# A change to a kernel

A Trainium2 kernel in raw Bass. Each change is traced through the code before it is run; then its result is given, and at the end why.

## The inputs

From the reference program:

~~~python
D_MODEL = 2048
BATCH = 1
SEQ = 256
DEPTH = 2
N_MIXERS = 2
N_SSD_LAYERS = (DEPTH + 1) // 2
N_DSA_LAYERS = DEPTH // 2
DN_ALPHA = (2.0 * DEPTH) ** 0.25
DN_BETA = (8.0 * DEPTH) ** -0.25
LN_EPS = 1e-5
RMS_EPS = 1e-6
SSD_EXPAND = 2
SSD_D_INNER = SSD_EXPAND * D_MODEL
SSD_HEAD_DIM = 64
SSD_N_HEADS = SSD_D_INNER // SSD_HEAD_DIM
SSD_N_GROUPS = 8
SSD_HEADS_PER_GROUP = SSD_N_HEADS // SSD_N_GROUPS
SSD_D_STATE = 128
SSD_D_CONV = 4
SSD_CHUNK = 256
SSD_CONV_DIM = SSD_D_INNER + 2 * SSD_N_GROUPS * SSD_D_STATE
SSD_IN_DIM = SSD_D_INNER + SSD_CONV_DIM + SSD_N_HEADS
SSD_NORM_GROUP = SSD_D_INNER // SSD_N_GROUPS
DSA_N_HEADS = 32
DSA_HEAD_DIM = 128
DSA_WIDTH = DSA_N_HEADS * DSA_HEAD_DIM
DSA_Q_RANK = 512
DSA_KV_RANK = 256
IDX_N_HEADS = 16
IDX_HEAD_DIM = 64
IDX_TOPK = 256
Q_BLOCK = 128
DSA_IN_DIM = DSA_Q_RANK + DSA_KV_RANK + IDX_HEAD_DIM + IDX_N_HEADS + DSA_WIDTH
CHUNK = 128
GMLP_EXPAND = 2
GMLP_WIDTH = GMLP_EXPAND * D_MODEL
GMLP_GROUPS = 16
def setup_inputs(seed=0):
    out = dict(first_inputs(seed))
    for name, value in second_inputs(seed + 1).items():
        if name != "x":
            out[name + "_2"] = value
    return out
def setup_inputs(seed=0):
    import zlib
    import numpy as np
    out = dict(_drawn_inputs(seed))
    spreads = {}
    factors = {'ssd_conv_b': 4.812,
     'ssd_d_skip': 8.0,
     'ssd_norm_g': 6.341,
     'dsa_q_norm_g': 8.0,
     'dsa_kv_norm_g': 8.0,
     'norm_g_2': 3.431,
     'a_v_norm_g_2': 8.0,
     'final_g_2': 2.848}
    for name, (base, spread) in spreads.items():
        noise = np.random.default_rng([zlib.crc32(name.encode()), seed]).standard_normal(out[name].shape)
        drawn = base * np.exp(spread * noise) if base else spread * noise
        out[name] = __import__('jax').numpy.asarray(drawn.astype(out[name].dtype))
    for name, factor in factors.items():
        out[name] = (out[name] * factor).astype(out[name].dtype)
    return out
~~~

## The kernel

This version passes the check below. Parts that the changes do not touch are left out, as marked.

~~~python
import numpy as np
import concourse.bass as bass
from concourse import mybir
F = mybir.dt.float32
R = mybir.dt.float32r
ALU = mybir.AluOpType
ACT = mybir.ActivationFunctionType
AX = mybir.AxisListType
P = 128
T = 256
DM = 2048
NR = 4
UW = 1024
# ... lines 14 to 19 left out
STILL, MOVING = 128, 496
LINES = {"CQ": MOVING, "CK": MOVING, "Wx7": STILL}
# ... lines 22 to 28 stand in the diff
        self.blocks = {}
        ssd_in = A["ssd_w_in"][0]
        self.mat("bc", 0, ssd_in, DM, [(8192, 512, 0)], 512)
# ... lines 32 to 73 left out
        self.order = []
        for u in self.units:
            if u[0] not in self.order:
# ... lines 77 to 83 stand in the diff
        for k in range(0, nt, n):
            m = min(n, nt - k)
            made.append(len(self.units))
            src = [(0, m, width, o, cn, w[k * P:(k + m) * P, c0:c0 + cn].rearrange("(k p) n -> p k n", p=P))
# ... lines 88 to 92 left out
    def pair(self, a, b, n):
        ua, ub = self.blocks[a], self.blocks[b]
        first = ua[0]
# ... lines 96 to 98 left out
        la, lb = len(ua) - n, len(ub) - n
        self.blocks[a] = list(range(first, first + n)) + list(range(first + 2 * n, first + 2 * n + la))
        self.blocks[b] = list(range(first + n, first + 2 * n)) + [first + 2 * n + la + i for i in range(lb)]
    def slots(self):
        first = {b: us[0] for b, us in self.blocks.items()}
        last = {b: us[-1] for b, us in self.blocks.items()}
# ... lines 105 to 126 stand in the diff
def flat(ap):
    return ap.rearrange("p a n -> p (a n)")
def brc(ap, n):
    return ap.unsqueeze(1).to_broadcast([P, n, ap.shape[1]])
def build(nc, A, out):
    at, bank, shapes = {}, {}, {n: a.shape for n, a in A.items()}
# ... lines 133 to 137 left out
def program(nc, A, out, at, bank, counting):
    plan = Plan(A)
    units = plan.units
# ... lines 141 to 144 left out
    unit_done = signal("pe_units_done")
    pe_made = signal("pe_side_done")
    cast_done = signal("act_casts_done")
    act_made = signal("act_side_done")
    rest_done = signal("dve_rests_done")
    dve_made = signal("dve_side_done")
    pool_made = signal("pool_done")
# ... lines 152 to 155 left out
    def up(s, *event):
        s.n += 1
        note(s, event)
        return s.sem, 1
# ... lines 160 to 163 left out
    def here(s, *event):
        note(s, event)
    def on(*event):
        if counting:
            return unit_done.sem, 1
        name, n = at[event]
        return signals[name].sem, n
    top = [16512]
    def place(name, shape, dt=F, off=None, line=None):
        size = 4 * int(np.prod(shape[1:]))
        if off is None:
            off = (top[0] + 63) // 64 * 64 if line is None else top[0] + (line - top[0]) % 512
            top[0] = off + size
        return nc.alloc_sbuf_tensor_at(name, shape, dt, offset=off, align_bytes=4)
# ... lines 178 to 183 left out
    AA = place("AA", [P, 16, 2, T], R, line=MOVING)
    TB = place("TB", [P, 2])
# ... lines 186 to 190 left out
    eps6 = place("eps6", [P, 2])
    RSK = place("RSK", [P, T])
    CC = place("CC", [P, 4])
# ... lines 194 to 196 left out
    YY = place("YY", [P, 32, 2, T], R, line=MOVING)
    y_at = top[0] - 4 * 64 * T
    lead = (STILL - MOVING) % 512
    YS = place("YS", [P, 16, 2, T], R, y_at + lead)
# ... lines 201 to 204 left out
    VS = place("VS", [P, 4, P], F, y_at + 16384)
    s_at = (top[0] + 63) // 64 * 64
# ... lines 207 to 219 left out
        ("CB", [P, 384], F), ("RI", [P, T], F), ("dtT", [P, 2, 64], F), ("csT", [P, 2, 64], F)])
# ... lines 221 to 226 stand in the diff
        ("SC", [P, 384], F), ("MA", [P, 384], F), ("TRL", [P, 384], F), ("PXB", [P, 2, 384], F),
        ("PT", [P, 384], F), ("M8", [P, 2, 8], F), ("MXB", [P, 2, 8], F)])
    RQ = VVB[:, 1, :, 0:T]
    (RES4, V5, U5, Z5, WS, WM, WR, BS, VS5, VR, GB) = region([
# ... lines 231 to 236 stand in the diff
        ("Z7", [P, 4, T], F), ("O7", [P, 4, T], F), ("ZMB", [P, 2, 384], F), ("LSB", [P, 2, 384], F),
        ("SPB", [P, 2, 384], F), ("NM", [P, 384], F), ("Wx7", [P, 2 * UW], R), ("TG", [P, P], F),
# ... lines 239 to 242 left out
    KW = VVB[:, 0, 0, 0:T]
# ... lines 244 to 249 stand in the diff
    cs_d = nc.dram_tensor("cs_scratch", [64, T], F)
    h2_d = nc.dram_tensor("h2_scratch", [2, 4, P, 512], F)
    def pair_of(u):
# ... lines 253 to 258 stand in the diff
        k = 24 if s == "z1" else 28
        return WY[k][:, 0:UW], WY[k][:, UW:2 * UW]
# ... lines 261 to 273 left out
        done = 0
# ... lines 275 to 285 left out
    def vc(name, i):
        a, b = col[name, i]
        return VC[:, a, b:b + 1]
    def g_of(b):
        return flat(G[:, 2 * plan.half[b]:2 * plan.half[b] + 2, :])
    def done(b):
        return on("unit", plan.blocks[b][-1])
    def walk(unit, go):
        active = []
        def start(name, *args, late=0):
            if name in go:
                active.append([late, go[name](*args)])
        def tick():
            for t in list(active):
                if t[0]:
                    t[0] -= 1
                elif next(t[1], "end") == "end":
                    active.remove(t)
        def drain():
            while active:
                tick()
        def run(b, *tasks, to=None, since=0):
            us = plan.blocks[b][since:to]
            for u in us:
                unit(u)
                if u == plan.blocks[b][-1]:
                    for t in tasks:
                        if isinstance(t, dict):
                            start(*t["do"], late=t["late"])
# ... lines 315 to 320 stand in the diff
        tick()
        run(("bc", 0), ("conv_bc", 0))
        run(("dt", 0), ("dt_task",))
# ... lines 324 to 330 left out
        run(("o1", 0), since=14)
        drain()
        start("ln_first", 1)
# ... lines 334 to 347 stand in the diff
        tick()
        run(("ms", 0), ("ev_ms",))
        run(("gate", 0), ("ev_gate", 0))
# ... lines 351 to 361 left out
        drain()
        start("set4")
        tick()
# ... lines 365 to 380 stand in the diff
            run(("z5", j), later(3, "ev_z5", j))
        run(("o3", 0))
        drain()
# ... lines 384 to 418 left out
    def sync_program():
# ... lines 420 to 425 left out
        def fetch(u):
            s = u % NR
            if u >= NR:
                e.wait_ge(*on("rest", u - NR))
            for a0, nk, width, o, cn, src in units[u][3]:
# ... lines 431 to 438 stand in the diff
            x = A["x"][0].rearrange("(t p) n -> p t n", p=P)
            for i, (c, w) in enumerate(((0, 256), (256, 256), (512, 512), (1024, 512), (1536, 512))):
# ... lines 441 to 515 left out
        walk(unit, dict(turn_in=turn_in, dt_task=dt_task, ssd=ssd, ev_ms=ev_ms, mix_w=mix_w, turn_h=turn_h,
                        set8=set8, finish=finish))
    def tensor_program():
        e = nc.tensor
        ring, holder = [0, 1, 2, 3], {}
        def mm(o, l, r, start, stop):
            return e.matmul(o, l, r, start=start, stop=stop, skip_group_check=True)
        def take(*name):
# ... lines 524 to 528 left out
            bank[name] = b
            return b
# ... lines 531 to 543 stand in the diff
                if i == 0:
# ... lines 545 to 547 left out
                for h in range(4):
                    o = G[:, half + h // 2, (h % 2) * T:(h % 2 + 1) * T]
                    for c in range(2):
                        mm(o, wh[:, h, c, :], CK[:, c, 0, :], c == 0 and h % 2 == 0, False)
                        mm(o, wh[:, h, c, :], CK[:, c, 1, :], False, False)
                        last = mm(o, wl[:, h, c, :], CK[:, c, 0, :], False, c == 1)
# ... lines 554 to 567 left out
            X = {"q": CQ, "qi": CQ, "o1": YY, "o2": YY, "o3": YY, "o4": YS}.get(name, AA)
# ... lines 569 to 571 left out
            nk = units[us[-1]][1][-1] + 1
            for j, k in enumerate(kts):
                if name == "bc" and i == 0 and k % 2 == 0:
                    e.wait_ge(*on("xt", k))
                if name in ("q", "qi") and i == 0 and k == 0:
# ... lines 577 to 588 stand in the diff
                        mm(o, xh, wl[:, j, :], False, False)
# ... lines 590 to 601 stand in the diff
            e.wait_ge(*on("ident"))
            for k in range(0, 16, 2):
                b = take("xt", k)
                if k in (0, 2, 4, 8, 12):
                    e.wait_ge(*on("x", (0, 2, 4, 8, 12).index(k)))
                for i in range(2):
                    for t in range(2):
                        last = transpose(M[:, b, (2 * i + t) * P:(2 * i + t + 1) * P],
# ... lines 610 to 631 left out
        def ssd(g):
            XG = XGB[:, g % 2]
# ... lines 634 to 688 left out
        def ln_sums(s, i):
            RES = (RES2, RES4)[s - 1]
            SQ, SU = (SQ2, SU2) if s == 1 else (SQ4, VA[:, 3:5, :])
# ... lines 692 to 694 left out
            if i == 0:
                for q in range(2):
                    b = take("ln", s, q)
                    ring.remove(b)
            b1, b2 = bank["ln", s, 0], bank["ln", s, 1]
            e.wait_ge(*on("ln_sum", s, i))
# ... lines 701 to 713 stand in the diff
            yield from ln_sums(s, i)
        def ones_of(name, i, src, what, last):
            if name not in bank_held:
                b = take(name)
                ring.remove(b)
                bank_held[name] = b
            b = bank_held[name]
            e.wait_ge(*on(*what))
            ones_sum(M[:, b, 0:T], src, i == 0, last).then_inc(*up(pe_made, name + "_m", i))
            if last:
                ring.append(b)
# ... lines 725 to 769 left out
        def attend(j, c):
            QK, VV = QKB[:, j % 2], VVB[:, j % 2]
            PX, PT_ = PXB[:, c, :], PTB[c]
            for h in (c, c + 2):
# ... lines 774 to 792 left out
                mm(M[:, b, P:T], VV[:, 1, h * P:(h + 1) * P], PT_[:, T:384], False, True).then_inc(
                    *up(pe_made, "pv_m3", j, h))
            yield
        def set4():
            here(unit_done, "end3", "unit")
# ... lines 798 to 810 stand in the diff
        def mix_w(j):
# ... lines 812 to 890 left out
        def turn_h():
            for j in range(4):
                for t in range(2):
                    b = take("ht", j, t)
                    for f in range(4):
                        last = transpose(M[:, b, f * P:(f + 1) * P], RES4[:, 4 * j + f, t * P:(t + 1) * P],
                                         ident[:, :])
                    last.then_inc(*up(pe_made, "ht_t", j, t))
                    yield
        def set8():
            here(unit_done, "end7", "unit")
# ... lines 902 to 914 stand in the diff
                if plan.prior[v] is not None:
                    e.wait_ge(*on("unit", plan.prior[v]))
                elif plan.slot[v] in ("y1", "z1"):
                    e.wait_ge(*on("vc_t"))
                elif plan.slot[v] == "y3":
# ... lines 920 to 925 stand in the diff
                e.copy(wh[:, 0:n], RAW[:, v % NR, 0:n]).then_inc(*up(cast_done, "cast", v))
        def head(dst, src, *event):
            return e.copy(dst, src).then_inc(*up(act_made, *event))
        def y_head(j, src, event, Y=YY):
            e.copy(Y[:, 4 * j:4 * j + 4, 0, :], src).then_inc(*up(act_made, *event))
        def turn_in():
# ... lines 932 to 959 left out
        def ssd(g):
            XG = flat(XGB[:, g % 2])
# ... lines 962 to 1005 left out
        def ln_first(s):
# ... lines 1007 to 1010 left out
            e.activation(PV, M[:, bank.get(("pv", s), 0), 0:T], ACT.Copy, scale=1.0 / 512).then_inc(
# ... lines 1012 to 1015 left out
        def ln_square(s, i):
# ... lines 1017 to 1025 stand in the diff
            e.activation(flat(SQ[:, 0:n, :]), flat(RES[:, k0:k0 + n, :]), ACT.Square).then_inc(
                *up(act_made, *(("ln_s", s, i) if n == 4 else ("ln_sq", s, i))))
# ... lines 1028 to 1073 stand in the diff
        def ev_cq():
            yield
            e.wait_ge(*on("g_read", ("cq", 0)))
            e.activation(flat(QKB[:, 0, 1]), flat(QKB[:, 0, 0]), ACT.Square).then_inc(*up(act_made, "cq_s"))
# ... lines 1078 to 1080 left out
            e.activation(RQ[:, 0, :], M[:, bank.get(("cqs",), 0), 0:T], ACT.Sqrt, scale=1.0 / 512,
                         bias=eps6[:, 0:1]).then_inc(*up(act_made, "read", "cqs"))
# ... lines 1083 to 1149 left out
        def gated(j):
            yield
            e.wait_ge(*on("og", j))
            if j == 7:
                e.wait_ge(*on("unit", plan.slot_end["y3"]))
            y_head(j, OT[:, :, :], ("y_h2", j))
            yield
        def set4():
            here(act_made, "end3", "act")
            e.wait_ge(*on("end3", "dve"))
# ... lines 1160 to 1167 stand in the diff
            e.wait_ge(*on("r5_m", 3))
            e.activation(RSK[:, :], M[:, bank.get(("r5",), 0), 0:T], ACT.Sqrt, scale=1.0 / DM,
                         bias=eps6[:, 0:1]).then_inc(*up(act_made, "read", "r5"))
            yield
        def ev_v5(j):
# ... lines 1173 to 1270 left out
        def finish():
# ... lines 1272 to 1275 left out
            for q in range(2):
                o = OUT[:, 1, 1024 * q:1024 * q + 1024]
                if q == 0:
                    e.wait_ge(*on("fg", 4, 1))
# ... lines 1280 to 1294 stand in the diff
                e.tensor_tensor(wl[:, 0:n], RAW[:, v % NR, 0:n], wh[:, 0:n].bitcast(F), ALU.subtract).then_inc(
                    *up(rest_done, "rest", v))
        def rest(dst, src, head):
            return e.tensor_tensor(dst, src, head.bitcast(F), ALU.subtract)
# ... lines 1299 to 1301 left out
        def turn_in():
# ... lines 1303 to 1311 left out
                e.tensor_copy(VC[:, i, 0:n], M[:, bank.get(("vc",), 0), i * P:i * P + n]).then_inc(
                    *up(dve_made, "vc"))
# ... lines 1314 to 1382 left out
        def ssd(g):
            XG = XGB[:, g % 2]
# ... lines 1385 to 1470 left out
            e.tensor_tensor(r, r, brc(PV, 4), ALU.subtract).then_inc(*up(dve_made, "ln_r", s, 0))
# ... lines 1472 to 1474 left out
        def ln_fold(s, i):
            RES = (RES2, RES4)[s - 1]
            SQ, SU = (SQ2, SU2) if s == 1 else (SQ4, VA[:, 3:5, :])
# ... lines 1478 to 1511 left out
        def ln_block(s, i):
# ... lines 1513 to 1517 left out
            e.wait_ge(*on("pre", s, i))
            if i > 0:
                e.wait_ge(*on("ln_m", s, i - 1))
            e.tensor_tensor(r, r, g_of(b)[:, 0:n * T], ALU.add).then_inc(*up(dve_made, "g_read", b))
            here(dve_made, "ln_r", s, i)
# ... lines 1523 to 1577 stand in the diff
            e.wait_ge(*on("end2", "pool"))
            e.wait_ge(*on("end2", "act"))
            yield
        def ev_cq():
            b = ("cq", 0)
            e.wait_ge(*done(b))
            e.tensor_copy(flat(QKB[:, 0, 0]), g_of(b)).then_inc(*up(dve_made, "g_read", b))
# ... lines 1585 to 1611 left out
            e.tensor_copy(KW[0:96, :], g_of(b)[0:96, 512:768]).then_inc(*up(dve_made, "g_read", b))
# ... lines 1613 to 1750 left out
        def set4():
# ... lines 1752 to 1755 left out
            for q, name in enumerate(("lg", "lb")):
                (a0, b0), (a1, b1) = col[name, 16], col["n2", 0]
                e.tensor_tensor(GB[:, q, :], VC[:, a0, b0:b0 + 16], VC[:, a1, b1:b1 + 16], ALU.mult).then_inc(
                    *up(dve_made, "gb"))
            e.wait_ge(*on("gb"))
# ... lines 1761 to 1771 stand in the diff
            e.wait_ge(*on("read", "r5"))
            e.reciprocal(RSK[:, :], RSK[:, :]).then_inc(*up(dve_made, "r5", "recip"))
# ... lines 1774 to 1865 left out
            e.tensor_tensor(r, r, g_of(b)[:, 0:n * T], ALU.add).then_inc(*up(dve_made, "g_read", b))
# ... lines 1867 to 2014 left out
        def finish():
# ... lines 2016 to 2021 left out
            for q in range(2):
                o = OUT[:, 0, 1024 * q:1024 * q + 1024]
                if q == 0:
                    e.wait_ge(*on("fg", 4, 1))
# ... lines 2026 to 2040 stand in the diff
            e.wait_ge(*on(name, "set"))
            for o in ((0,) if t.shape[1] == P else (0, 256)):
                e.affine_select(out=t[:, o:o + P], in_=t[:, o:o + P], compare_op=compare, fill=fill, base=0,
                                pattern=[[pattern, P]], channel_multiplier=mult).then_inc(*up(pool_made, name))
        def turn_in():
# ... lines 2046 to 2051 left out
        def gate_z(g):
# ... lines 2053 to 2060 left out
            e.tensor_tensor(SZ[:, 0:2, :], SZ[:, 0:2, :], SZ[:, 2:4, :], ALU.add).then_inc(
                *up(pool_made, "fold2", g))
            e.wait_ge(*on("fold2", g))
# ... lines 2064 to 2076 stand in the diff
            e.wait_ge(*on("end2", "act"))
# ... lines 2078 to 2099 stand in the diff
            e.wait_ge(*on("end6", "act"))
# ... lines 2101 to 2104 left out
        def ev_o4(j):
# ... lines 2106 to 2109 left out
            for t in range(2):
                o = OUT[:, t, c:c + w]
# ... lines 2112 to 2118 stand in the diff
    scalar_program()
# ... lines 2120 to 2142 left out
~~~

## The check

Each version is built for the chip and then run in the instruction-level simulator with its race detector on. The run must end, and the outputs must be finite and agree with the reference within bounds. A version can fail by a data race, a semaphore race, a deadlock, NaN or inf, wrong values, a read of memory that it has not written, or a refusal by the build. The simulator fills memory that was never written with NaN and refuses most reads of bytes that still belong to an earlier tile.

## Change 1, to the kernel above

~~~diff
--- before.py
+++ after.py
@@ -22,7 +22,9 @@
 GATES = ((1, 2), (3,), (4,), (5,), (6,), (7,), (), ())
 OUT_COLS = ((0, 4), (4, 4), (8, 4), (12, 2), (14, 1), (15, 1))
 LAST_COLS = ((0, 512), (512, 512), (1024, 512), (1536, 256), (1792, 256))
-CHUNKS = ((0, 1), (1, 1)) + tuple((k, 2) for k in range(2, 16, 2))
+HALF = 128
+PARTS = ((0, 2), (2, 2), (4, 4), (8, 4), (12, 4))
+HALVED = (("o1", 5), ("cq", 0), ("o2", 5), ("v5", 0))
 class Plan:
     def __init__(self, A):
         self.units = []
@@ -77,7 +79,17 @@
                 self.order.append(u[0])
         self.half = {b: i % 2 for i, b in enumerate(self.order)}
         self.before = {b: self.order[i - 2] if i > 1 else None for i, b in enumerate(self.order)}
+        self.steps = []
+        for b in self.order:
+            us = self.blocks[b]
+            n = 4 if b in HALVED else 0
+            self.steps += [(u, h) for h in range(2) for u in us[:n]] + [(u, None) for u in us[n:]]
+        self.steps.sort(key=self.place)
         self.slots()
+    def place(self, step):
+        u, h = step
+        first = self.blocks[self.units[u][0]][0]
+        return (u, 0) if h is None else (first, 1 + h, u)
     def mat(self, name, i, w, K, cols, width):
         n, nt = UW // width, K // P
         made = self.blocks[name, i] = []
@@ -105,22 +117,29 @@
         extra = {"y1": (first["bc", 1], last["z", 7] + 1), "z1": (first["bc", 1], last["z", 6] + 1),
                  "y3": (first["ms", 0], last["gate", 7] + 1), "y5": (first["v5", 0], last["z5", 6] + 1),
                  "x7": (first["k7", 0], last["z7", 3] + 1)}
+        for i in range(4):
+            extra[f"a{i}"] = (self.blocks["o1", 1][14], first["ms", 0])
+        for i in range(3):
+            extra[f"b{i}"] = (first["o2", 1], first["v5", 1])
         free = [(i, None) for i in range(3)]
         self.slot, self.prior, self.turn = {}, {}, {}
         self.slot_end, ready = {}, 0
-        for u in range(len(self.units)):
+        for u, h in self.steps:
             for name, (a, z) in extra.items():
-                if u == a:
+                if u == a and h != 1:
                     free.append((name, None))
-            alive = 3 + sum(a <= u < z for a, z in extra.values())
             free = [x for x in free if x[0] not in extra or u < extra[x[0]][1]]
-            while ready < min(u + alive, len(self.units)) and free:
-                self.slot[ready], self.prior[ready] = free.pop(0)
-                self.turn.setdefault(u, []).append(ready)
+            while ready < len(self.units):
+                fit = [x for x in free if str(x[0])[0] not in "ab" or ready < extra[x[0]][1]]
+                if not fit:
+                    break
+                free.remove(fit[0])
+                self.slot[ready], self.prior[ready] = fit[0]
+                self.turn.setdefault((u, h), []).append(ready)
                 ready += 1
-            s = self.slot[u]
-            free.append((s, u))
-            self.slot_end[s] = u
+            if h != 0:
+                free.append((self.slot[u], u))
+                self.slot_end[self.slot[u]] = u
 class Signal:
     def __init__(self, nc, name):
         self.name, self.sem, self.n = name, nc.alloc_semaphore(name), 0
@@ -221,6 +240,12 @@
     RES2, PV2, SQ2, SU2, MU2, RS2 = region([
         ("RES2", [P, 16, T], F), ("PV2", [P, T], F), ("SQ2", [P, 4, T], F), ("SU2", [P, 2, T], F),
         ("MU2", [P, T], F), ("RS2", [P, T], F)])
+    after = [s_at + 4 * (16 * T + T + 4 * T + 2 * T + T + T)]
+    WA = []
+    for i in range(4):
+        after[0] += (STILL - after[0]) % 512
+        WA.append(place(f"WA{i}", [P, 2 * UW], R, after[0]))
+        after[0] += 8 * UW
     (CK, CQ, QKB, VVB, SG, OT, KI, WT, SC, MA, TRL, PXB, PT, M8, MXB) = region([
         ("CK", [P, 2, 2, T], R), ("CQ", [P, 4, 2, T], R), ("QKB", [P, 2, 2, 4, T], F),
         ("VVB", [P, 2, 2, 512], F), ("SG", [P, 3, 4, T], F), ("OT", [P, 4, T], F), ("KI", [P, T], F), ("WT", [P, 2, 16], F),
@@ -231,6 +256,12 @@
         ("RES4", [P, 16, T], F), ("V5", [P, 2, 4096], F), ("U5", [P, 4, T], F), ("Z5", [P, 4, T], F),
         ("WS5", [P, 2, P], F), ("WM5", [P, 2, P], F), ("WR5", [P, 2, 2, P], F), ("BS5", [P, 2, P], F),
         ("VS5", [P, 2, 8], F), ("VR5", [P, 2], F), ("GB5", [P, 2, 16], F)])
+    after[0] = s_at + 4 * (16 * T + 5 * T)
+    WB = []
+    for i in range(3):
+        after[0] += (STILL - after[0]) % 512
+        WB.append(place(f"WB{i}", [P, 2 * UW], R, after[0]))
+        after[0] += 8 * UW
     (_, SQ6, GH6) = region([("keep6", [P, 16, T], F), ("SQ6", [P, 4, T], F), ("GH6", [P, 4, T], F)])
     (_, Q7, K7, V7, Z7, O7, ZMB, LSB, SPB, NM, W7, TG, HT) = region([
         ("keep7", [P, 16, T], F), ("Q7", [P, 4, T], F), ("K7", [P, 4, T], F), ("V7", [P, 2, 512], F),
@@ -244,6 +275,7 @@
     PTB = (PT, SC)
     OUT = flat(RES4[:, :, :]).rearrange("p (t n) -> p t n", t=2)
     SQ4, GH4 = U5, Z5
+    GHH = flat(Z5[:, :, :]).rearrange("p (a b n) -> p a b n", a=2, b=4)
     VA = V5[:, 0, 0:5 * T].rearrange("p (a n) -> p a n", a=5)
     G = nc.alloc_psum_tensor("G", [P, 4, 512], F)
     M = nc.alloc_psum_tensor("M", [P, 4, 512], F)
@@ -253,6 +285,9 @@
         s = plan.slot[u]
         if s in (0, 1, 2):
             w = (W3M if units[u][0][0] == "o4" else W3)[s]
+            return w[:, 0:UW], w[:, UW:2 * UW]
+        if str(s)[0] in "ab":
+            w = (WA if s[0] == "a" else WB)[int(s[1])]
             return w[:, 0:UW], w[:, UW:2 * UW]
         if s == "x7":
             return W7[:, 0:UW], W7[:, UW:2 * UW]
@@ -315,6 +350,18 @@
                         else:
                             start(*t)
                 tick()
+        def twice(b, *tasks):
+            us = plan.blocks[b]
+            for h in range(2):
+                for u in us[:4]:
+                    unit(u, h)
+                    if u == us[3] and h == 0:
+                        for t in tasks:
+                            start(*t[:-1], late=t[-1])
+                    tick()
+            for u in us[4:]:
+                unit(u)
+                tick()
         def later(n, *do):
             return {"do": do, "late": n}
         start("turn_in")
@@ -334,14 +381,10 @@
         start("ln_prepare", 1)
         tick()
         run(("o1", 1), later(5, "ln_block", 1, 1), since=14)
-        for i in range(2, 6):
+        for i in range(2, 5):
             run(("o1", i), ("ln_block", 1, i))
-        drain()
-        start("ln_end", 1)
-        tick()
-        start("norm_in", 1)
-        tick()
-        run(("cq", 0))
+        twice(("o1", 5), ("ln_close", 1, 0))
+        twice(("cq", 0))
         drain()
         start("set3")
         start("ev_cq")
@@ -365,16 +408,15 @@
         start("ln_first", 2)
         start("ln_prepare", 2)
         tick()
-        for i in range(1, 6):
+        for i in range(1, 5):
             run(("o2", i), ("ln_block", 2, i))
-        drain()
-        start("ln_end", 2)
-        tick()
-        start("norm_in", 2)
-        start("rms4", late=1)
-        tick()
-        for j in range(8):
-            run(("v5", j), later(9 if j == 0 else 1 if j == 1 else 0, "ev_v5", j))
+        twice(("o2", 5), ("ln_close", 2, 0))
+        twice(("v5", 0), ("rms4", 2))
+        run(("v5", 1), to=5)
+        start("ev_v5", 0)
+        run(("v5", 1), later(1, "ev_v5", 1), since=5)
+        for j in range(2, 8):
+            run(("v5", j), ("ev_v5", j))
         for j in range(8):
             start("mix_w", j)
             run(("u5", j), ("ev_u5", j))
@@ -431,8 +473,8 @@
                 dst = RAW[:, s, a0:a0 + nk * width].rearrange("p (k n) -> p k n", k=nk)[:, :, o:o + cn]
                 e.dma_start(dst, src).then_inc(*landed(raw_here[s], "raw", u))
             fetched[0] = u + 1
-        def unit(u):
-            for v in plan.turn.get(u, ()):
+        def unit(u, h=None):
+            for v in plan.turn.get((u, h), ()):
                 while fetched[0] < min(v + NR + 1, len(units)):
                     fetch(fetched[0])
         def turn_in():
@@ -531,13 +573,14 @@
         def transpose(o, i, idn):
             return e.transpose(o, i, idn)
         A_AT = {"bc": "xt", "dt": "xt", "x": "xt", "z": "xt"}
-        def unit(u):
+        def unit(u, part=None):
             b, kts, width, _ = units[u]
             name, i = b
             us = plan.blocks[b]
-            if u == us[0] and plan.before[b]:
+            if u == us[0] and plan.before[b] and part != 1:
                 e.wait_ge(*on("g_read", plan.before[b]))
-            e.wait_ge(*on("rest", u))
+            if part != 1:
+                e.wait_ge(*on("rest", u))
             wh, wl = pair_of(u)
             half = 2 * plan.half[b]
             if name == "k":
@@ -577,12 +620,12 @@
                     e.wait_ge(*on("cq"))
                 if name in ("o1", "o2", "o3", "o4") and i < 2 and k % 4 == 0:
                     e.wait_ge(*on(name + "_in", k // 4))
-                if (name == "cq" or (name, i) in (("v5", 0),)) and k in [c[0] for c in CHUNKS]:
-                    e.wait_ge(*on("at" + ("1" if name == "cq" else "2"), k))
+                if b in (("cq", 0), ("v5", 0)) and k in [c[0] for c in PARTS]:
+                    e.wait_ge(*on("at1" if name == "cq" else "at2", k, 1 if part is None else part))
                 if (name, i) == ("q7", 0) and k in [c[0] for c in OUT_COLS]:
                     e.wait_ge(*on("at3", k))
                 if name in ("v5", "v7", "o4"):
-                    for t in range(2):
+                    for t in range(2) if part is None else (part,):
                         o = G[:, half + t, 0:width]
                         xh, xl = (X[:, k, q, t * P:(t + 1) * P] for q in range(2))
                         mm(o, xh, wh[:, j, :], k == 0, False)
@@ -590,12 +633,19 @@
                         last = mm(o, xl, wh[:, j, :], False, k == nk - 1)
                 else:
                     for f in range(width // P):
-                        o = G[:, half + f // 2, (f % 2) * T:(f % 2 + 1) * T]
+                        a, z = (0, T) if part is None else (HALF * part, HALF * part + HALF)
+                        o = G[:, half + f // 2, (f % 2) * T + a:(f % 2) * T + z]
+                        first = f % 2 == 0 and part != 1
+                        if part is not None and width == P:
+                            o, first = G[:, half + part, 0:HALF], True
                         h, l = wh[:, j, f * P:(f + 1) * P], wl[:, j, f * P:(f + 1) * P]
-                        mm(o, h, X[:, k, 0, :], k == 0 and f % 2 == 0, False)
-                        mm(o, h, X[:, k, 1, :], False, False)
-                        last = mm(o, l, X[:, k, 0, :], False, k == nk - 1)
-            last.then_inc(*up(unit_done, "unit", u))
+                        mm(o, h, X[:, k, 0, a:z], k == 0 and first, False)
+                        mm(o, h, X[:, k, 1, a:z], False, False)
+                        last = mm(o, l, X[:, k, 0, a:z], False, k == nk - 1)
+            if part != 0:
+                last.then_inc(*up(unit_done, "unit", u))
+            elif u == us[3]:
+                last.then_inc(*up(pe_made, "half", b))
         def ones_sum(o, src, first=True, last=True):
             return mm(o, ones[:, :], src, first, last)
         def turn_in():
@@ -701,13 +751,30 @@
             vals = [SU[:, 0, :]] if n == 4 else [RES[:, k0 + f, :] for f in range(n)]
             sqs = [SQ[:, 0, :]] if n == 4 else [SQ[:, f, :] for f in range(n)]
             for f, v in enumerate(vals):
-                ones_sum(M[:, b1, 0:T], v, i == 0 and f == 0, i == 5 and f == n - 1)
+                ones_sum(M[:, b1, 0:T], v, i == 0 and f == 0, False)
             e.wait_ge(*on("ln_sq", s, i))
             for f, v in enumerate(sqs):
-                last = ones_sum(M[:, b2, 0:T], v, i == 0 and f == 0, i == 5 and f == n - 1)
+                last = ones_sum(M[:, b2, 0:T], v, i == 0 and f == 0, False)
             last.then_inc(*up(pe_made, "ln_m", s, i))
-            if i == 5:
-                ring.extend((b1, b2))
+            yield
+        def ln_close(s):
+            RES, SQ = ((RES2, SQ2), (RES4, SQ4))[s - 1]
+            b1, b2 = bank["ln", s, 0], bank["ln", s, 1]
+            for h in range(2):
+                a, z = HALF * h, HALF * h + HALF
+                yield
+                if h == 1:
+                    yield
+                    yield
+                    yield
+                e.wait_ge(*on("ln_r", s, 5, h))
+                if h == 1:
+                    e.wait_ge(*on("ln_mu", s, 0))
+                    e.wait_ge(*on("ln_mm", s, 0))
+                ones_sum(M[:, b1, a:z], RES[:, 15, a:z], False, True).then_inc(*up(pe_made, "ln_s1", s, h))
+                e.wait_ge(*on("ln_sq", s, 5, h))
+                ones_sum(M[:, b2, a:z], SQ[:, 0, a:z], False, True).then_inc(*up(pe_made, "ln_m", s, 5, h))
+            ring.extend((b1, b2))
             yield
         def ln_block(s, i):
             yield
@@ -798,13 +865,13 @@
             here(pe_made, "end3", "pe")
             yield
         def rms4():
-            for i, k in enumerate(range(0, 16, 4)):
-                yield
-                yield
-                yield
-                ones_of("r5", i, SQ4[:, 0, :], ("r5_f", i), i == 3)
-            yield
-            yield
+            yield
+            yield
+            for i in range(4):
+                yield
+                SQ = SQ4 if i % 2 == 0 else GH4
+                ones_of("r5", i, SQ[:, 0, :], ("r5_f", i), i == 3)
+                yield
             yield
             turn_scale("r5")
             yield
@@ -902,13 +969,13 @@
             here(pe_made, "end7", "pe")
             yield
         walk(unit, dict(turn_in=turn_in, dt_task=dt_task, ssd=ssd, gate_z=gate_z, ln_first=ln_first,
-                        ln_block=ln_block, set3=set3, ev_cq=ev_cq, ev_ms=ev_ms, index=index, attend=attend,
+                        ln_block=ln_block, ln_close=ln_close, set3=set3, ev_cq=ev_cq, ev_ms=ev_ms, index=index, attend=attend,
                         set4=set4, rms4=rms4, mix_w=mix_w, ev_u5=ev_u5, set6=set6, ev_o3=ev_o3, scale7=scale7,
                         set7=set7, stick=stick, turn_h=turn_h, set8=set8))
     def scalar_program():
         e = nc.scalar
-        def unit(u):
-            for v in plan.turn.get(u, ()):
+        def unit(u, h=None):
+            for v in plan.turn.get((u, h), ()):
                 n = used(v)
                 wh, _ = pair_of(v)
                 e.wait_ge(*on("raw", v))
@@ -920,6 +987,11 @@
                     e.wait_ge(*on("unit", plan.blocks["o1", 5][-1]))
                 elif plan.slot[v] == "y5":
                     e.wait_ge(*on("unit", plan.blocks["o2", 5][-1]))
+                elif str(plan.slot[v])[0] == "a":
+                    e.wait_ge(*on("end1", "dve"))
+                elif str(plan.slot[v])[0] == "b":
+                    e.wait_ge(*on("end3", "dve"))
+                    e.wait_ge(*on("end3", "pe"))
                 elif plan.slot[v] == "x7":
                     e.wait_ge(*on("end6", "dve"))
                     e.wait_ge(*on("end6", "pe"))
@@ -1017,9 +1089,6 @@
             RES = (RES2, RES4)[s - 1]
             SQ = (SQ2, SQ4)[s - 1]
             k0, n = OUT_COLS[i]
-            if i == 5:
-                e.wait_ge(*on("eps"))
-                e.activation(TB[:, :], eps6[:, :], ACT.Sqrt).then_inc(*up(act_made, "tb", s))
             e.wait_ge(*on("ln_r", s, i))
             if i > 0:
                 e.wait_ge(*on("ln_m", s, i - 1))
@@ -1028,46 +1097,69 @@
             yield
         def ln_block(s, i):
             yield from ln_square(s, i)
-        def ln_end(s):
+        def ln_close(s):
+            RES, SQ = ((RES2, SQ2), (RES4, SQ4))[s - 1]
             PV, RS = (PV2[:, :], RS2[:, :]) if s == 1 else (VA[:, 0, :], VA[:, 2, :])
-            b1 = bank.get(("ln", s, 0), 0)
-            e.wait_ge(*on("ln_m", s, 5))
-            e.activation(PV, M[:, b1, 0:T], ACT.Square, scale=1.0 / DM).then_inc(*up(act_made, "ln_mm", s))
-            e.wait_ge(*on("read", "ln", s, 1))
-            e.activation(RS, RS, ACT.Sqrt, bias=eps6[:, 1:2]).then_inc(*up(act_made, "ln_sd", s))
-            yield
-        def norm_in(s):
-            RES = (RES2, RES4)[s - 1]
-            def gain(c):
-                k, n = CHUNKS[c]
-                if c == 0:
-                    return
+            def square(h):
+                a, z = HALF * h, HALF * h + HALF
+                if h == 0:
+                    e.wait_ge(*on("eps"))
+                    e.activation(TB[:, :], eps6[:, :], ACT.Sqrt).then_inc(*up(act_made, "tb", s))
+                    e.wait_ge(*on("ln_m", s, 4))
+                e.wait_ge(*on("ln_r", s, 5, h))
+                e.activation(SQ[:, 0, a:z], RES[:, 15, a:z], ACT.Square).then_inc(*up(act_made, "ln_sq", s, 5, h))
+            def root(h):
+                a, z = HALF * h, HALF * h + HALF
+                e.wait_ge(*on("ln_s1", s, h))
+                if h == 0:
+                    e.wait_ge(*on("pre", s, 5))
+                e.activation(PV[:, a:z], M[:, bank.get(("ln", s, 0), 0), a:z], ACT.Square, scale=1.0 / DM
+                             ).then_inc(*up(act_made, "ln_mm", s, h))
+                e.wait_ge(*on("ln_var", s, h))
+                e.activation(RS[:, a:z], RS[:, a:z], ACT.Sqrt, bias=eps6[:, 1:2]).then_inc(
+                    *up(act_made, "ln_sd", s, h))
+            def part(h, c):
+                a, z = HALF * h, HALF * h + HALF
+                k, n = PARTS[c]
+                e.wait_ge(*on("nrm", s, h, c))
+                if s == 2 and 5 * h + c > 1:
+                    e.wait_ge(*on("at2", *((PARTS[c - 2][0], h) if c > 1 else (PARTS[c + 3][0], 0))))
                 for i in range(n):
                     f = k + i
-                    if i == 0:
-                        e.wait_ge(*on("nrm", s, c))
-                        if s == 2 and c > 1:
-                            e.wait_ge(*on("at2", CHUNKS[c - 2][0]))
                     if s == 1:
-                        e.activation(RES[:, f, :], RES[:, f, :], ACT.Identity, scale=vc("lg", f),
-                                     bias=vc("lb", f)).then_inc(*up(act_made, "gain", s, c))
+                        e.activation(RES[:, f, a:z], RES[:, f, a:z], ACT.Identity, scale=vc("lg", f),
+                                     bias=vc("lb", f)).then_inc(*up(act_made, "gain", s, h, c))
                     else:
-                        e.activation(GH4[:, 2 * (c % 2) + i, :], RES[:, f, :], ACT.Identity,
+                        e.activation(GHH[:, (5 * h + c) % 2, i, :], RES[:, f, a:z], ACT.Identity,
                                      scale=GB[:, 0, f:f + 1], bias=GB[:, 1, f:f + 1]).then_inc(
-                                         *up(act_made, "gain", s, c))
-            def half(c):
-                k, n = CHUNKS[c]
-                src = RES[:, k:k + n, :] if s == 1 else GH4[:, 2 * (c % 2):2 * (c % 2) + n, :]
-                e.wait_ge(*on("gain", s, c))
-                e.copy(AA[:, k:k + n, 0, :], src).then_inc(*up(act_made, "at_h", s, c))
-            half(0)
-            gain(1)
-            half(1)
-            yield
-            for c in range(2, len(CHUNKS)):
-                gain(c)
-                half(c)
-                yield
+                                         *up(act_made, "gain", s, h, c))
+                src = RES[:, k:k + n, a:z] if s == 1 else GHH[:, (5 * h + c) % 2, 0:n, :]
+                e.wait_ge(*on("gain", s, h, c))
+                e.copy(AA[:, k:k + n, 0, a:z], src).then_inc(*up(act_made, "at_h", s, h, c))
+            square(0)
+            yield
+            root(0)
+            yield
+            part(0, 0)
+            part(0, 1)
+            yield
+            part(0, 2)
+            yield
+            square(1)
+            part(0, 3)
+            yield
+            part(0, 4)
+            root(1)
+            yield
+            part(1, 0)
+            part(1, 1)
+            yield
+            part(1, 2)
+            yield
+            part(1, 3)
+            yield
+            part(1, 4)
+            yield
         def set3():
             here(act_made, "end2", "act")
             yield
@@ -1160,8 +1252,17 @@
             e.wait_ge(*on("end3", "pe"))
             yield
         def rms4():
-            for i in range(4):
-                yield
+            for i, k in enumerate(range(0, 16, 4)):
+                SQ = SQ4 if i % 2 == 0 else GH4
+                e.wait_ge(*on("h4", i))
+                if i > 1:
+                    e.wait_ge(*on("r5_m", i - 2))
+                elif i == 0:
+                    e.wait_ge(*on("ln_m", 2, 5, 1))
+                else:
+                    e.wait_ge(*on("at2", 12, 1))
+                e.activation(flat(SQ[:, :, :]), flat(RES4[:, k:k + 4, :]), ACT.Square).then_inc(
+                    *up(act_made, "r5_s", i))
                 yield
                 yield
             yield
@@ -1280,15 +1381,15 @@
                 e.activation(o, o, ACT.Copy, scale=RR[:, 1:2]).then_inc(*up(act_made, "final", q, 1))
             yield
         walk(unit, dict(turn_in=turn_in, conv_bc=conv_bc, dt_task=dt_task, ssd=ssd, gate_z=gate_z,
-                        ln_first=ln_first, ln_block=ln_block, ln_end=ln_end, norm_in=norm_in, set3=set3,
+                        ln_first=ln_first, ln_block=ln_block, ln_close=ln_close, set3=set3,
                         ev_cq=ev_cq, ev_ms=ev_ms, ev_gate=ev_gate, index=index, ev_k=ev_k, attend=attend,
                         gated=gated, set4=set4, rms4=rms4, ev_v5=ev_v5, ev_u5=ev_u5, ev_z5=ev_z5, set6=set6,
                         ev_o3=ev_o3, scale7=scale7, set7=set7, stick=stick, gated7=gated7, ev_z7=ev_z7,
                         set8=set8, finish=finish))
     def vector_program():
         e = nc.vector
-        def unit(u):
-            for v in plan.turn.get(u, ()):
+        def unit(u, h=None):
+            for v in plan.turn.get((u, h), ()):
                 n = used(v)
                 wh, wl = pair_of(v)
                 e.wait_ge(*on("cast", v))
@@ -1523,55 +1624,81 @@
             if n != 4:
                 here(dve_made, "ln_sum", s, i)
             yield from ln_fold(s, i)
-        def ln_end(s):
+        def ln_close(s):
             RES = (RES2, RES4)[s - 1]
             PV, MU, RS = (PV2[:, :], MU2[:, :], RS2[:, :]) if s == 1 else (VA[:, 0, :], VA[:, 1, :], VA[:, 2, :])
             b1, b2 = bank.get(("ln", s, 0), 0), bank.get(("ln", s, 1), 0)
-            e.wait_ge(*on("ln_mm", s))
-            e.scalar_tensor_tensor(out=RS, in0=M[:, b2, 0:T], scalar=1.0 / DM, in1=PV, op0=ALU.mult,
-                                   op1=ALU.subtract).then_inc(*up(dve_made, "read", "ln", s, 1))
-            e.tensor_scalar(MU, M[:, b1, 0:T], 1.0 / DM, None, ALU.mult).then_inc(
-                *up(dve_made, "read", "ln", s, 0))
-            e.wait_ge(*on("read", "ln", s, 0))
-            e.tensor_tensor(RES[:, 0, :], RES[:, 0, :], MU, ALU.subtract).then_inc(*up(dve_made, "less", s, 0))
-            e.wait_ge(*on("ln_sd", s))
-            e.reciprocal(RS, RS).then_inc(*up(dve_made, "ln_rs", s))
-            yield
-        def norm_in(s):
-            RES = (RES2, RES4)[s - 1]
-            RS = RS2[:, :] if s == 1 else VA[:, 2, :]
-            def normal(c):
-                if c >= len(CHUNKS):
-                    return
-                k, n = CHUNKS[c]
-                r = RES[:, k:k + n, :]
-                if c == 0:
-                    e.wait_ge(*on("ln_rs", s))
-                else:
-                    e.wait_ge(*on("less", s, k + n - 1))
-                e.tensor_tensor(r, r, brc(RS, n), ALU.mult).then_inc(*up(dve_made, "nrm", s, c))
-            def gain0():
-                d = RES[:, 0, :] if s == 1 else GH4[:, 0, :]
-                gain, bias = (vc("lg", 0), vc("lb", 0)) if s == 1 else (GB[:, 0, 0:1], GB[:, 1, 0:1])
-                e.wait_ge(*on("nrm", s, 0))
-                e.tensor_scalar(d, RES[:, 0, :], gain, bias, ALU.mult, ALU.add).then_inc(
-                    *up(dve_made, "gain", s, 0))
-            def half(c):
-                k, n = CHUNKS[c]
-                src = RES[:, k:k + n, :] if s == 1 else GH4[:, 2 * (c % 2):2 * (c % 2) + n, :]
-                e.wait_ge(*on("at_h", s, c))
-                rest(AA[:, k:k + n, 1, :], src, AA[:, k:k + n, 0, :]).then_inc(*up(dve_made, f"at{s}", k))
-            normal(0)
-            gain0()
-            normal(1)
-            half(0)
-            normal(2)
-            half(1)
-            yield
-            for c in range(2, len(CHUNKS)):
-                normal(c + 1)
-                half(c)
-                yield
+            b = ("o1" if s == 1 else "o2", 5)
+            def total(h):
+                a, z = HALF * h, HALF * h + HALF
+                e.wait_ge(*(done(b) if h else on("half", b)))
+                if h == 0:
+                    e.wait_ge(*on("pre", s, 5))
+                e.tensor_tensor(RES[:, 15, a:z], RES[:, 15, a:z], g_of(b)[:, 512 * h:512 * h + HALF], ALU.add).then_inc(
+                    *up(dve_made, "ln_r", s, 5, h))
+                if h == 1:
+                    here(dve_made, "g_read", b)
+            def scale(h):
+                a, z = HALF * h, HALF * h + HALF
+                e.wait_ge(*on("ln_mm", s, h))
+                e.wait_ge(*on("ln_m", s, 5, h))
+                e.scalar_tensor_tensor(out=RS[:, a:z], in0=M[:, b2, a:z], scalar=1.0 / DM, in1=PV[:, a:z],
+                                       op0=ALU.mult, op1=ALU.subtract).then_inc(*up(dve_made, "ln_var", s, h))
+                e.tensor_scalar(MU[:, a:z], M[:, b1, a:z], 1.0 / DM, None, ALU.mult).then_inc(
+                    *up(dve_made, "ln_mu", s, h))
+                if h == 1:
+                    here(dve_made, "read", "ln", s, 0)
+                    here(dve_made, "read", "ln", s, 1)
+                e.wait_ge(*on("ln_mu", s, h))
+                e.tensor_tensor(RES[:, 0:2, a:z], RES[:, 0:2, a:z], brc(MU[:, a:z], 2), ALU.subtract).then_inc(
+                    *up(dve_made, "less", s, h, 0))
+                e.wait_ge(*on("ln_sd", s, h))
+                e.reciprocal(RS[:, a:z], RS[:, a:z]).then_inc(*up(dve_made, "ln_rs", s, h))
+            def normal(h, c):
+                a, z = HALF * h, HALF * h + HALF
+                k, n = PARTS[c]
+                r = RES[:, k:k + n, a:z]
+                e.wait_ge(*on("ln_rs", s, h))
+                e.wait_ge(*on("less", s, h, c))
+                e.tensor_tensor(r, r, brc(RS[:, a:z], n), ALU.mult).then_inc(*up(dve_made, "nrm", s, h, c))
+            def tails(h, c):
+                a, z = HALF * h, HALF * h + HALF
+                k, n = PARTS[c]
+                src = RES[:, k:k + n, a:z] if s == 1 else GHH[:, (5 * h + c) % 2, 0:n, :]
+                e.wait_ge(*on("at_h", s, h, c))
+                rest(AA[:, k:k + n, 1, a:z], src, AA[:, k:k + n, 0, a:z]).then_inc(*up(dve_made, f"at{s}", k, h))
+            def first_three(h):
+                normal(h, 0)
+                normal(h, 1)
+                tails(h, 0)
+                normal(h, 2)
+                tails(h, 1)
+            total(0)
+            yield
+            scale(0)
+            yield
+            first_three(0)
+            yield
+            normal(0, 3)
+            tails(0, 2)
+            yield
+            total(1)
+            normal(0, 4)
+            tails(0, 3)
+            yield
+            tails(0, 4)
+            scale(1)
+            yield
+            first_three(1)
+            yield
+            normal(1, 3)
+            tails(1, 2)
+            yield
+            normal(1, 4)
+            tails(1, 3)
+            yield
+            tails(1, 4)
+            yield
         def set3():
             here(dve_made, "end2", "dve")
             e.wait_ge(*on("end2", "dve"))
@@ -1761,11 +1888,10 @@
             yield
         def rms4():
             for i, k in enumerate(range(0, 16, 4)):
-                e.wait_ge(*on("at2", k + 2))
+                e.wait_ge(*on("at2", max(2, k), 1))
                 for f in range(k, k + 4):
                     e.tensor_scalar(RES4[:, f, :], RES4[:, f, :], vc("lg", 16 + f), vc("lb", 16 + f), ALU.mult,
                                     ALU.add).then_inc(*up(dve_made, "h4", i))
-                yield
                 yield
                 yield
             yield
@@ -2026,15 +2152,14 @@
                 e.tensor_scalar(o, o, RR[:, 0:1], None, ALU.mult).then_inc(*up(dve_made, "final", q, 0))
             yield
         walk(unit, dict(turn_in=turn_in, conv_bc=conv_bc, dt_task=dt_task, ssd=ssd, gate_z=gate_z,
-                        ln_first=ln_first, ln_prepare=ln_prepare, ln_block=ln_block, ln_end=ln_end,
-                        norm_in=norm_in, set3=set3, ev_cq=ev_cq, ev_ms=ev_ms, ev_qi=ev_qi, index=index,
+                        ln_first=ln_first, ln_prepare=ln_prepare, ln_block=ln_block, ln_close=ln_close, set3=set3, ev_cq=ev_cq, ev_ms=ev_ms, ev_qi=ev_qi, index=index,
                         ev_q=ev_q, ev_v=ev_v, attend=attend, gated=gated, set4=set4, rms4=rms4, ev_v5=ev_v5,
                         mix_w=mix_w, ev_u5=ev_u5, ev_z5=ev_z5, set6=set6, ev_o3=ev_o3, scale7=scale7,
                         set7=set7, ev_q7=ev_q7, ev_k7=ev_k7, ev_v7=ev_v7, ev_z7=ev_z7, stick=stick,
                         gated7=gated7, turn_h=turn_h, set8=set8, ev_o4=ev_o4, finish=finish))
     def pool_program():
         e = nc.gpsimd
-        def unit(u):
+        def unit(u, h=None):
             pass
         def triangle(t, value, compare, fill, pattern, mult, name):
             e.memset(t[:, :], value).then_inc(*up(pool_made, name, "set"))
@@ -2064,13 +2189,21 @@
             e.tensor_tensor(SZ[:, 0:1, :], SZ[:, 0:1, :], SZ[:, 1:2, :], ALU.add).then_inc(
                 *up(pool_made, "fold", g))
             yield
-        def ln_end(s):
+        def ln_close(s):
             RES, MU = ((RES2, MU2[:, :]), (RES4, VA[:, 1, :]))[s - 1]
-            e.wait_ge(*on("read", "ln", s, 0))
-            for k in range(1, 16):
-                e.tensor_tensor(RES[:, k, :], RES[:, k, :], MU, ALU.subtract).then_inc(
-                    *up(pool_made, "less", s, k))
-            yield
+            for h in range(2):
+                a, z = HALF * h, HALF * h + HALF
+                yield
+                if h == 1:
+                    yield
+                    yield
+                    yield
+                e.wait_ge(*on("ln_mu", s, h))
+                for c in range(1, 5):
+                    k, n = PARTS[c]
+                    r = RES[:, k:k + n, a:z]
+                    e.tensor_tensor(r, r, brc(MU[:, a:z], n), ALU.subtract).then_inc(
+                        *up(pool_made, "less", s, h, c))
         def set3():
             here(pool_made, "end2", "pool")
             e.wait_ge(*on("end2", "dve"))
@@ -2078,22 +2211,15 @@
             triangle(TRL, 1.0, ALU.is_ge, 0.0, -1, 1, "trl")
             yield
         def rms4():
-            for i, k in enumerate(range(0, 16, 4)):
-                yield
-                e.wait_ge(*on("h4", i))
-                if i == 0:
-                    e.wait_ge(*on("ln_m", 2, 5))
-                else:
-                    e.wait_ge(*on("r5_m", i - 1))
-                e.tensor_tensor(SQ4[:, :, :], RES4[:, k:k + 4, :], RES4[:, k:k + 4, :], ALU.mult).then_inc(
-                    *up(pool_made, "r5_s", i))
+            for i in range(4):
+                SQ = SQ4 if i % 2 == 0 else GH4
+                yield
                 e.wait_ge(*on("r5_s", i))
-                e.tensor_tensor(SQ4[:, 0:2, :], SQ4[:, 0:2, :], SQ4[:, 2:4, :], ALU.add).then_inc(
+                e.tensor_tensor(SQ[:, 0:2, :], SQ[:, 0:2, :], SQ[:, 2:4, :], ALU.add).then_inc(
                     *up(pool_made, "r5_2", i))
                 e.wait_ge(*on("r5_2", i))
-                e.tensor_tensor(SQ4[:, 0:1, :], SQ4[:, 0:1, :], SQ4[:, 1:2, :], ALU.add).then_inc(
+                e.tensor_tensor(SQ[:, 0:1, :], SQ[:, 0:1, :], SQ[:, 1:2, :], ALU.add).then_inc(
                     *up(pool_made, "r5_f", i))
-                yield
                 yield
         def set7():
             e.wait_ge(*on("end6", "dve"))
@@ -2112,7 +2238,7 @@
                 e.wait_ge(*on("sq8", j, t))
                 e.tensor_tensor(o, o, FG[:, c:c + w], ALU.mult).then_inc(*up(pool_made, "fg", j, t))
             yield
-        walk(unit, dict(turn_in=turn_in, gate_z=gate_z, ln_end=ln_end, set3=set3, rms4=rms4, set7=set7,
+        walk(unit, dict(turn_in=turn_in, gate_z=gate_z, ln_close=ln_close, set3=set3, rms4=rms4, set7=set7,
                         ev_o4=ev_o4))
     sync_program()
     tensor_program()
~~~

### Trace

1. Hunks in order.
- Constants: `CHUNKS` becomes `PARTS` (2,2,4,4,4), plus `HALF` and `HALVED`.
- `Plan`: `steps`, `place`; slot names a0..a3 and b0..b2; `turn` keyed by (unit, half).
- Placement: `WA0..3` after the RES2 group, `WB0..2` inside V5, `GHH` as a view of Z5.
- `pair_of`, `twice`, and the walk around o1/cq and o2/v5.
- Sync `unit`; PE `unit` with `part`; `ln_close` on four engines; `rms4` moves its squares to ACT; ACT waits for a/b slots.

2. Are the halves legal in PSUM? For ("o1",5) the width is 128, `o, first = G[:, half + part, 0:HALF], True`, so each half opens its own bank. DVE `total(h)` reads `g_of(b)[:, 512 * h:512 * h + HALF]`, the same banks, after "half" or `done(b)`. For cq, part 0 f=0 starts the bank and clears its bits. Part 1 has `first` False and lands on clear bits in columns 128:256, so it overwrites (the Trainium skill's page on PSUM: a matmul without the first flag overwrites where the bit is clear). Units 4..7 accumulate over 0:256. v5 uses bank `half + t`. This holds.

3. Do the ln banks collide? PE half 1 writes b1 and b2 after `ln_mu s 0` and `ln_mm s 0`. DVE's read of b2 precedes `ln_mu` on its queue, and both are counted on `dve_made`. ACT's read of b1 is `ln_mm`. All three readers are ordered.

4. Does `ln_close` deadlock? Tick 1 follows o1,5 unit 3 part 0. ACT does square(0), root(0), parts 0-1, part 2, square(1)+part 3, part 4+root(1). DVE does total(0), scale(0), first_three(0), 3, total(1)+4, tails+scale(1). PE does half 0 at tick 2 and half 1 at tick 6, which comes after cq unit 0 part 0. That unit needs `at1 0,0`, produced at DVE tick 3. scale(1) needs `ln_m 5,1` from PE tick 6 and `ln_sd` from ACT tick 6; root(1) needs `ln_var` before that in DVE. Cq unit 2 part 0 needs `at1 4,0`, DVE tick 4. Cq part 1 begins at tick 10 and needs first_three(1), tick 7. No cycle appears.

5. Slots by hand. Let s = `blocks["o1",1][14]`. With three base slots, `ready` is s+2 when step s begins, with one base slot free; a0..a3 are appended. Assignments: s+2 base, s+3 a0, s+4 a1, s+5 a2, s+6 a3. From there each freed slot goes to the unit seven later, and halving keeps the order of frees (part 0 frees nothing, part 1 frees in unit order). So a3 holds s+6, 13, 20, 27, 34, 41.

6. Which unit is s+41? At `UW` 1024: o1,1 ends at s+1 (entries 14 and 15, from `pair` with 14 as `since=14` suggests). o1,2 (512 wide, 32 k tiles) takes 16 units, s+2..s+17. o1,3 (256 wide) takes 8, to s+25. o1,4 takes 4, to s+29. o1,5 takes 4, to s+33. cq (16 k tiles by 2) takes 8, s+34..s+41. So the last cq unit, k 14 and 15, sits in WA3. The limit `first["ms",0]` is s+42 if ms follows cq as the walk has it, which admits it. The `mat` calls for these are left out, so the counts rest on the printed widths.

7. Where is WA3? The base is s_at + 4·25·256 = s_at+25600, padded by d2 < 512 to 128 mod 512. WA3 covers 50176+d2 to 58368+d2, the low halves from 54272+d2. In the next group: CK 4096, CQ to 12288, QKB to 28672, VVB to 36864, SG to 49152, OT to 53248, KI to 54272, WT to 54400, SC to 55936, MA to 57472, TRL to 59008. The printed `LINES` puts CK at 496 mod 512, a pad d1 with d1−d2 equal to 368 or −144. TRL starts at most at about 57840+d2, below 58368+d2. So TRL overlaps the low half of WA3 either way. The body of `region` is left out, but no padding of this size removes the overlap.

8. Who orders the TRL write after PE's reads of WA3? Pool `set3` is `here(pool_made, "end2", "pool")`, `e.wait_ge(*on("end2", "dve"))`, `e.wait_ge(*on("end2", "act"))`, then `triangle(TRL, 1.0, ...)`. There is no wait on a unit and no "end2" of PE. `here(dve_made, "end2", "dve")` marks the last `dve_made` count, at earliest `tails(1, 4)`, the `at1 12,1` event. ACT's mark is its last `act_made`, in part(1,4). Rests and casts count on other semaphores.

9. Could PE be finished by then anyway? PE waits for exactly that event: `e.wait_ge(*on("at1" ..., k, 1 ...))` at k = 12, so units 6 and 7 of cq run only after it. Those are 2 units × 2 k × 4 f × 3 matmuls = 48 matmuls, the last 24 reading WA3. Pool becomes free at the same event. Nothing on Pool's path leads back to the last cq unit. The Trainium skill's overview says the engines run in parallel and meet only through semaphores. In the old code TRL lay over no weight slot in use during cq.

10. Do other new writers into this area wait? `ev_cq` on DVE begins with `e.wait_ge(*done(b))`, which covers QKB and, behind it, RQ and CQ. That one is ordered; Pool's is not.

11. Remaining places. WB covers about 21504 to 46592 of the RES4 group, above VA's end at 21504 and below U5 at 49152. `ev_v5` of j=0 starts after v5,0 is complete, and ACT casts into b slots wait for `end3` of dve and pe. In `rms4`, SQ4 and GH4 alternate; ACT waits `r5_m, i-2`, and at i=1 `at2 12,1` for GH4's last reader. These are ordered. What `end1` covers for WA rests on left-out lines.

12. Weighing: arithmetic and PSUM groups hold, and no cycle was found. The one fault is Pool's memset and select of TRL over WA3 while PE may still read the last cq weights. It exists on every schedule as an unordered pair, and is met soon after the first layer norm. The race detector should report it first; wrong values would be only a consequence.

Verdict before the run: it fails with a data race (chance of passing: 7 in 100).

### Result

The version failed with a data race.

~~~text
RaceCondition: Single-core race (core 0)
WRITE(TRL_107) without proper synchronization with prior op READ(WA3_96) which is PE instruction #5916, but this WRITE is only synchronized with PE instructions through #5820.
Prior Instruction I-8238 :  PE Matmult out=[dt.float32@G_set+1920:[[2048, 128], [1, 128]]] in=[dt.float32r@AA_56_set+640:[[8192, 128], [1, 128]], dt.float32r@WA3_96_set+1920:[[2048, 128], [1, 128]]] start_tensor_calc=False stop_tensor_calc=False tile_size=(128, 128) tile_position=(0, 0)  update:S[pe_units_done]++1
Current Instruction I-30330 :  PL Memset wait:S[act_side_done]>=127 out=[dt.float32@TRL_107_set:[[384, 128], [1, 384]]] mode=Const constant=1065353216  update:S[pool_done]++1
~~~

## Trying a fix

Steps 7 to 10 found this fault: Pool's `triangle(TRL, ...)` overwrites WA3. The message's `#5916` is the PE read of `WA3_96`; the memset of `TRL_107` is ordered with PE only through `#5820`. Pool must wait for `cq`'s last unit. The other printed writer, `ev_cq`, already waits.

~~~diff
--- before.py
+++ after.py
@@ -2207,4 +2207,5 @@
         def set3():
             here(pool_made, "end2", "pool")
+            e.wait_ge(*on("unit", plan.blocks["cq", 0][-1]))
             e.wait_ge(*on("end2", "dve"))
             e.wait_ge(*on("end2", "act"))
~~~

The last `cq` unit raises `pe_units_done` behind every matmul that reads the a slots, and those reads follow their casts and rests, so the memset comes after all of them. `end2` of Pool is marked before the wait and no `cq` unit needs `set3`, so no cycle arises. The remaining risk is the second layer norm, which the failed run did not reach: WB, GHH and the alternating squares of `rms4`, with some lines left out. Chance of passing: 80 in 100.

The patched version passed the check.

The run confirms that Pool's wait for the last `cq` unit removes the race and makes no deadlock, and it reached the second layer norm; the patched version was not run on a chip. This cures the fault and gives up only the overlap of the `TRL` writes with `cq` units. `ev_cq` on the vector engine is not the only other printed writer: `KW[0:96, :]` is also written in that area, later on the same engine and so behind `ev_cq`'s wait; its own wait stands in left-out lines.

## Why change 1 failed

The rule, from the Trainium skill's overview, is that engines meet only through semaphores, so Pool's write must be ordered, directly or through another engine, after an event that PE raises behind its last read of the slot. Before the change no weight slot in use during `cq` lay under `TRL`, and the two `end2` waits were enough. On a chip, units 6 and 7 start only after the `at1` event that also frees Pool, so weights could be overwritten before they are read (not run).

The trace in hindsight. The forecast before the run was right. Steps 7 to 9 decided it. Recounted: 25600, 58368, 57472 to 59008, s+34 as the first `cq` unit, and 48 matmuls after the k = 12 wait all hold. Step 6 named the last `cq` unit; the message names `cq` unit 0 in the same slot, which step 5's slot distance of seven gives as s+34. The offsets `AA_56_set+640` and `WA3_96_set+1920` place the read in the second half of that unit, so the reads at risk are more than the ones that step 9 counts. Step 6 rested on left-out `mat` calls, step 7 on the left-out body of `region`. The message settles the overlap; what `end1` covers is not shown faulty by the passing run of the patched version.

To carry over. When new weight slots are laid in the space of a later phase, list each engine's first write there and check that it is ordered, directly or through another engine's event, after the last PE unit reading the slot. The `end2` counts of the vector and scalar engines do not cover PE's reads here.
